# A change to a kernel

A Trainium2 kernel in Tile. Each change is traced through the code before it is run; then its result is given, and at the end why.

## The inputs

From the reference program:

~~~python
D_MODEL = 1024
BATCH = 1
SEQ = 1024
DEPTH = 2
CHUNK = 64
N_A = DEPTH // 2
N_B = DEPTH - N_A
GMLP_BLOCK = 128
GATE_DIM = 2 * D_MODEL
A_GROUPS = 8
A_GROUP_DIM = GATE_DIM // A_GROUPS
B_HEADS = 8
QK_NOPE = 128
QK_ROPE = 64
V_HEAD = 128
Q_LORA = 384
KV_LORA = 256
ROPE_THETA = 10000.0
Q_BLOCK = 128
D_FF = 4 * D_MODEL
EPS = 1e-6
kernel_name = "yoco_gmlp_mla_sqrelu_trunk"
_drawn_inputs = setup_inputs
def setup_inputs(seed: int = 0) -> dict:
    key = jax.random.key(seed)
    ks = jax.random.split(key, 24)
    def nrm(k, shape, fan_in, mult=1.0):
        return jax.random.normal(k, shape, jnp.float32) * (mult * fan_in ** -0.5)
    def gain(k, shape):
        return 1.0 + 0.05 * jax.random.normal(k, shape, jnp.float32)
    x = jax.random.normal(ks[0], (BATCH, SEQ, D_MODEL), jnp.float32)
    offset = jax.random.randint(ks[1], (BATCH, 1), 0, 4096, dtype=jnp.int32)
    positions = offset + jnp.arange(SEQ, dtype=jnp.int32)[None, :]
    return {
        "x": x,
        "positions": positions,
        "norm_mix_g": gain(ks[2], (DEPTH, D_MODEL)),
        "norm_mlp_g": gain(ks[3], (DEPTH, D_MODEL)),
        "a_w_in": nrm(ks[4], (N_A, D_MODEL, 2 * GATE_DIM), D_MODEL),
        "a_ln_v_g": gain(ks[5], (N_A, GATE_DIM)),
        "a_ln_v_b": 0.02 * jax.random.normal(ks[6], (N_A, GATE_DIM), jnp.float32),
        "a_w_s": nrm(ks[7], (N_A, A_GROUPS, GMLP_BLOCK, GMLP_BLOCK), GMLP_BLOCK, 0.5),
        "a_b_s": 1.0 + 0.1 * jax.random.normal(ks[8], (N_A, A_GROUPS, GMLP_BLOCK), jnp.float32),
        "a_w_out": nrm(ks[9], (N_A, GATE_DIM, D_MODEL), GATE_DIM),
        "b_w_q_a": nrm(ks[10], (N_B, D_MODEL, Q_LORA), D_MODEL),
        "b_q_norm_g": gain(ks[11], (N_B, Q_LORA)),
        "b_w_q_b": nrm(ks[12], (N_B, Q_LORA, B_HEADS * (QK_NOPE + QK_ROPE)), Q_LORA),
        "b_w_o": nrm(ks[13], (N_B, B_HEADS * V_HEAD, D_MODEL), B_HEADS * V_HEAD),
        "kv_src_norm_g": gain(ks[14], (D_MODEL,)),
        "kv_w_a": nrm(ks[15], (D_MODEL, KV_LORA + QK_ROPE), D_MODEL),
        "kv_a_norm_g": gain(ks[16], (KV_LORA,)),
        "kv_w_b": nrm(ks[17], (KV_LORA, B_HEADS * (QK_NOPE + V_HEAD)), KV_LORA),
        "mlp_w1": nrm(ks[18], (DEPTH, D_MODEL, D_FF), D_MODEL),
        "mlp_w2": nrm(ks[19], (DEPTH, D_FF, D_MODEL), D_FF, 0.5),
        "final_norm_g": gain(ks[20], (D_MODEL,)),
    }
def setup_inputs(seed=0):
    import zlib
    import numpy as np
    out = dict(_drawn_inputs(seed))
    spreads = {}
    factors = {'a_ln_v_g': 4.544,
     'a_ln_v_b': 8.0,
     'b_q_norm_g': 8.0,
     'kv_src_norm_g': 5.178,
     'kv_a_norm_g': 5.189}
    for name, (base, spread) in spreads.items():
        noise = np.random.default_rng([zlib.crc32(name.encode()), seed]).standard_normal(out[name].shape)
        drawn = base * np.exp(spread * noise) if base else spread * noise
        out[name] = __import__('jax').numpy.asarray(drawn.astype(out[name].dtype))
    for name, factor in factors.items():
        out[name] = (out[name] * factor).astype(out[name].dtype)
    return out
~~~

## The kernel

This version passes the check below. Parts that the changes do not touch are left out, as marked.

~~~python
import math
from contextlib import ExitStack
import concourse.bass as bass
import concourse.tile as tile
from concourse import mybir
from concourse.masks import make_identity
from concourse._compat import with_exitstack
F32 = mybir.dt.float32
F32R = mybir.dt.float32r
I32 = mybir.dt.int32
BF16 = mybir.dt.bfloat16
AF = mybir.ActivationFunctionType
# ... lines 13 to 16 left out
P = 128
S = 1024
D = 1024
NT = S // P
NK = D // P
GATE = 2 * D
GROUPS = 8
BLK = 128
H = 8
DN = 128
DR = 64
DV = 128
QL = 384
KVL = 256
DFF = 4 * D
EPS = 1e-6
THETA = 10000.0
CHUNK = 64
NEG = -3.0e38
N_SLOT = 31
N_W = 6
# ... lines 38 to 44 stand in the diff
    pi = Fraction(314159265358979323846264338327950288419716939937510, 10 ** 50)
    rest = 1 / (2 * pi)
    out = []
    for _ in range(n):
# ... lines 49 to 55 left out
def trunk_kernel(ctx: ExitStack, tc: tile.TileContext, ins, out):
    nc = tc.nc
    cpool = ctx.enter_context(tc.tile_pool(name="cpool", bufs=1))
    act = ctx.enter_context(tc.tile_pool(name="act", bufs=N_SLOT))
    wp = ctx.enter_context(tc.tile_pool(name="wp", bufs=N_W))
    wrp = ctx.enter_context(tc.tile_pool(name="wrp", bufs=N_WR))
    stp = ctx.enter_context(tc.tile_pool(name="stp", bufs=N_ST))
# ... lines 63 to 66 left out
    def nm(s):
        uid[0] += 1
        return f"{s}{uid[0]}"
    def slot(shape, dt, name):
        return act.tile(shape, dt, tag="s", name=nm(name))
    def wslot(shape, dt, name):
        return wp.tile(shape, dt, tag="w", name=nm(name))
    def t2(shape, name, dt=F32):
        return t2p.tile(shape, dt, tag="t2", name=nm(name))
    def ps(name):
        return psp.tile([P, 512], F32, tag="ps", name=nm(name))
    def flat(ap):
        return ap.rearrange("p a b -> p (a b)")
    tmp = t2([P, 2, P], "tmp0")
    make_identity(nc, tmp[:, 0])
    identr = cpool.tile([P, P], F32R, name="identr")
    nc.vector.tensor_copy(identr, tmp[:, 0])
    nc.vector.memset(tmp[:, 1], 1.0)
    onesr = cpool.tile([P, P], F32R, name="onesr")
# ... lines 86 to 97 stand in the diff
        ("lng", ins["a_ln_v_g"][0], 16), ("lnb", ins["a_ln_v_b"][0], 16),
        ("final", ins["final_norm_g"], 8), ("src", ins["kv_src_norm_g"], 8),
# ... lines 100 to 116 stand in the diff
    def rsqrt(dst, src, mult, n):
        xx = cpool.tile([P, 8], F32, tag="rs_x", bufs=2, name=nm("rsx"))[:, :n]
        ii = cpool.tile([P, 8], I32, tag="rs_i", bufs=2, name=nm("rsi"))[:, :n]
        aa = cpool.tile([P, 8], F32, tag="rs_a", bufs=2, name=nm("rsa"))[:, :n]
        yy = cpool.tile([P, 8], F32, tag="rs_y", bufs=2, name=nm("rsy"))[:, :n]
# ... lines 122 to 131 stand in the diff
            nc.tensor.matmul(p[:, t:t + 1], lhsT=ssq[:, (4 * j + t) * P:(4 * j + t + 1) * P], rhs=ones[:, 0:1],
                             start=True, stop=True)
        return p[:, 0:4]
    def bcast_rows(dst, col, j):
        pp = ps("bcp")
        for t in range(4):
            dg = cpool.tile([P, P], F32, tag="dg", bufs=2, name=nm("dg"))
            nc.vector.tensor_scalar(dg, ident, col[:, 4 * j + t:4 * j + t + 1], None, op0=ALU.mult)
            nc.tensor.matmul(pp[:, t * P:(t + 1) * P], lhsT=ones, rhs=dg, start=True, stop=True)
        nc.vector.tensor_copy(dst[:, j * 512:(j + 1) * 512], pp)
    def split(hi, lo, src):
        nc.scalar.copy(hi, src)
        nc.vector.tensor_tensor(lo, src, hi.bitcast(F32), op=ALU.subtract)
    def split_gain(hi, lo, src, g):
        nc.scalar.mul(hi, src, g)
        nc.vector.scalar_tensor_tensor(lo, src, g, hi.bitcast(F32), op0=ALU.mult, op1=ALU.subtract)
    PASSES = ((0, 0), (0, 1), (1, 0))
    def quarter(raw):
        q = []
        for p in range(4):
            x = slot([P, 2, 512], F32R, "xq")
# ... lines 153 to 161 stand in the diff
        return w
    def prod(o, w, xq, first):
        for p in range(4):
            for ip, (wi, xi) in enumerate(PASSES):
                nc.tensor.matmul(o, lhsT=w[:, wi, p, :], rhs=xq[p][:, xi, :],
                                 start=first and p == 0 and ip == 0, stop=p == 3 and ip == 2,
                                 skip_group_check=True)
    def load_rows(src, k_par, csl, pool=None):
        shape = [P, 4, csl.stop - csl.start]
        r = slot(shape, F32, "wr") if pool == "s" else wrp.tile(shape, F32, tag="wr", name=nm("wr"))
        nc.sync.dma_start(r, src[k_par][:, :, csl])
# ... lines 173 to 192 stand in the diff
        A11, A21, A12, A22 = R[0][:, :, lo], R[0][:, :, hi], R[1][:, :, lo], R[1][:, :, hi]
        w1 = w_piece(A11)
        S1 = stp.tile([P, 4, P], F32, tag="st", name=nm("S1"))
        nc.gpsimd.tensor_tensor(S1, A21, A22, op=ALU.add)
        S2 = stp.tile([P, 4, P], F32, tag="st", name=nm("S2"))
        nc.gpsimd.tensor_tensor(S2, S1, A11, op=ALU.subtract)
        nc.gpsimd.tensor_tensor(A21, A11, A21, op=ALU.subtract)
# ... lines 200 to 206 left out
        nc.gpsimd.tensor_tensor(S2, A12, S2, op=ALU.subtract)
# ... lines 208 to 224 left out
    h_d = [scratch(1, f"h_d{i}")[0] for i in range(4)]
    y_d = [scratch(4, f"y_d{i}") for i in range(2)]
    g_d = scratch(2, "g_d")
    o_d = scratch(1, "o_d")
    NF = DR // 2
    cosT = cpool.tile([P, NT, NF], F32, name="cosT")
    sinT = cpool.tile([P, NT, NF], F32, name="sinT")
    def rope_tables():
# ... lines 233 to 243 left out
        it = t2([P, 2, NT * NF], "rope_i", I32)
        rr = t2([P, NT * NF], "rope_r", F32R)
        ang, lo, acc, f = (fr[:, i] for i in range(4))
# ... lines 247 to 252 left out
        hi = rr.bitcast(F32)
        nc.vector.tensor_tensor(lo, ang, hi, op=ALU.subtract)
# ... lines 255 to 269 left out
        nc.vector.tensor_scalar(f, acc, 0.25, None, op0=ALU.add)
        wrap(f)
        nc.scalar.activation(flat(sinT), acc, AF.Sin, scale=2.0 * math.pi)
        nc.scalar.activation(flat(cosT), f, AF.Sin, scale=2.0 * math.pi)
    def rope(dst, src, t0, nt, nh):
        c = cosT[:, t0:t0 + nt, :].unsqueeze(2).broadcast_to([P, nt, nh, NF])
        s = sinT[:, t0:t0 + nt, :].unsqueeze(2).broadcast_to([P, nt, nh, NF])
        x1, x2 = src[:, :, :, 0:NF], src[:, :, :, NF:DR]
        for (p1, p2, op, d) in ((x1, x2, ALU.subtract, dst[:, :, :, 0:NF]), (x2, x1, ALU.add, dst[:, :, :, NF:DR])):
            tt = t2([P, 2, nt, nh, NF], "rt")
            nc.vector.tensor_tensor(tt[:, 0], p1, c, op=ALU.mult)
            nc.vector.tensor_tensor(tt[:, 1], p2, s, op=ALU.mult)
            nc.vector.tensor_tensor(d, tt[:, 0], tt[:, 1], op=op)
    ssx = cpool.tile([P, NT], F32, name="ssx")
# ... lines 284 to 321 stand in the diff
            for t in range(4):
                oo = o[t // 2][:, (t % 2) * 256:(t % 2 + 1) * 256]
                for p in range(4):
                    for ip, (wi, xi) in enumerate(((0, 0), (1, 0), (0, 1))):
# ... lines 326 to 330 left out
        def v_out(V, m, j, psum=None):
            for t in range(4):
                src = V[:, t, :] if psum is None else psum[t // 2][:, (t % 2) * 256:(t % 2 + 1) * 256]
# ... lines 334 to 346 left out
        S1 = wslot([P, 4, 256], F32, "vS1")
        nc.gpsimd.tensor_tensor(S1, R[1, 0], R[1, 1], op=ALU.add)
# ... lines 349 to 353 left out
        nc.gpsimd.tensor_tensor(S1, S1, R[0, 0], op=ALU.subtract)
# ... lines 355 to 358 left out
        nc.gpsimd.tensor_tensor(R[0, 0], R[0, 0], R[1, 0], op=ALU.subtract)
# ... lines 360 to 363 left out
        tok_prod(a, R[1, 1], X0[4], False)
        v_out(slot([P, 4, 256], F32, "V"), 1, 0, a)
        nc.gpsimd.tensor_tensor(S1, R[0, 1], S1, op=ALU.subtract)
        tok_prod(c, S1, X0[3], False)
# ... lines 368 to 373 stand in the diff
    rstd = cpool.tile([P, NT], F32, name="rstd")
    rsqrt(rstd, mv[:, :, 1], 1.0, NT)
    def spatial(g):
        wsb = cpool.tile([P, 2, P], F32, tag="wsb", bufs=2, name=nm("wsb"))
# ... lines 378 to 384 left out
        for part in range(2):
            nc.tensor.matmul(wps[:, P:2 * P], lhsT=onesr, rhs=wsT[:, part], start=part == 0, stop=part == 1)
        B2 = cpool.tile([P, 2, P], F32, tag="B2", bufs=2, name=nm("B2"))
        for m in range(2):
            nc.vector.scalar_tensor_tensor(B2[:, m, :], wps[:, P:2 * P], gain("lnb", 2 * g + m), wsb[:, 1],
                                           op0=ALU.mult, op1=ALU.add)
# ... lines 391 to 397 stand in the diff
        V = []
        for j in range(2):
            v = slot([P, 4, 256], F32, "V")
            nc.sync.dma_start(v, v_d[g, j])
# ... lines 402 to 405 left out
        def gate(m, j, u, in_psum):
            sl = slice(j * 512, (j + 1) * 512)
            if in_psum:
                src, u = u, t2([P, 512], "u")
# ... lines 410 to 416 left out
            for t in range(4):
                for ip, (vi, wi) in enumerate(PASSES):
                    nc.tensor.matmul(pv[:, t * P:(t + 1) * P], lhsT=vh[:, vi, t, :], rhs=wsT[:, wi, :],
                                     start=ip == 0, stop=ip == 2)
            sv = t2([P, 4, P], "sv")
# ... lines 422 to 442 stand in the diff
            def loadB(i, j):
                B[i, j] = []
                for pp in range(2):
# ... lines 446 to 513 stand in the diff
        if (i, p) == (0, 0):
            nc.scalar.activation(ssq[:, sl], hn, AF.Square)
        else:
            sq = t2([P, 512], "sq")
            nc.scalar.activation(sq, hn, AF.Square)
            nc.gpsimd.tensor_tensor(ssq[:, sl], ssq[:, sl], sq, op=ALU.add)
    def collector(gname):
        ssq = cpool.tile([P, S], F32, tag="ssq", name=nm("ssq"))
        order = {}
        def after(i, j, p, hn, x):
            if gname is None:
                nc.scalar.copy(x, hn)
            else:
                nc.scalar.mul(x, hn, gain(gname, 2 * p + i))
            first = order.setdefault(j, (i, p))
# ... lines 529 to 642 stand in the diff
                    t = 2 * q + t2_
# ... lines 644 to 662 stand in the diff
        w = [stp.tile(shape, F32R, tag="st", name=nm(name)) for _ in range(2)]
        split(w[0], w[1], r)
        return w
    def project(w, T, name):
        res = []
        for j in range(2):
            o = ps(name + "p")
            for k in range(len(T)):
                for ip, (wi, xi) in enumerate(PASSES):
                    nc.tensor.matmul(o, lhsT=w[wi][:, k, :], rhs=T[k][j][:, xi, :],
                                     start=k == 0 and ip == 0, stop=k == len(T) - 1 and ip == 2)
            x = slot([P, 2, 512], F32R, name)
# ... lines 675 to 684 stand in the diff
            for i in range(2):
                t = 2 * tp + i
                for k in range(2):
                    for ip, (wi, xi) in enumerate(((0, 0), (1, 0), (0, 1))):
                        nc.tensor.matmul(o[:, i * 256:(i + 1) * 256],
                                         lhsT=ckvT[k][t // 4][:, xi, (t % 4) * P:(t % 4 + 1) * P], rhs=flat(wv[k][wi]),
                                         start=k == 0 and ip == 0, stop=k == 1 and ip == 2)
            v = slot([P, 2, 2, 2 * DV], F32R, "vt")
# ... lines 693 to 707 stand in the diff
            ti = slice((i % 4) * P, (i % 4 + 1) * P)
            qp = qh[:, i * P:(i + 1) * P]
            ql = qt[i // 4]
            ops = [(ql[:, 0, ti], kt, 0), (ql[:, 0, ti], kt, 1), (ql[:, 1, ti], kt, 0), (qp, kpe, 0), (qp, kpe, 1)]
# ... lines 712 to 723 left out
            pr = wrp.tile([P, S], F32, tag="wr", name=nm("prob"))
            for c, n in chunks:
                nc.scalar.activation(pr[:, c * 512:c * 512 + n], sc[c][:, 0:n], AF.Exp, bias=mx[:, 2:3], scale=scale,
                                     accum_out=mx[:, 3 + c:4 + c])
            if len(chunks) > 1:
                nc.vector.tensor_tensor(mx[:, 3:4], mx[:, 3:4], mx[:, 4:5], op=ALU.add)
# ... lines 730 to 741 stand in the diff
            blocks = [(0, 0), (0, 1), (1, 0), (1, 1)] if g < jp else [(0, 0), (0, 1), (1, 1)]
            for n, (b, ii) in enumerate(blocks):
                kb = 2 * g + b
                nc.tensor.transpose(pt[:, n * P:(n + 1) * P], prob[ii][:, kb * P:(kb + 1) * P], ident)
            n = len(blocks) * P
# ... lines 747 to 752 stand in the diff
            c0 = 256 * (kb % 2)
            for ip, (vi, pi) in enumerate(PASSES):
                nc.tensor.matmul(po[:, q0:256], lhsT=vt[kb // 2][:, vi, kb % 2, vsl],
                                 rhs=PT[kb // 2][:, pi, c0:c0 + 256 - q0],
# ... lines 757 to 759 left out
        of = ofs[h, jp // 2]
        nc.scalar.copy(of[0][:, (jp % 2) * 256:(jp % 2 + 1) * 256], po[:, :256])
        of[1] += 1
# ... lines 763 to 790 stand in the diff
    count = [0, 0]
    def after4(i, j, p, hn, x):
        nc.scalar.mul(x, hn, gain("final", 2 * p + i))
        pt = ps("fin")
# ... lines 795 to 801 left out
        if count[j] == NK:
            rj = rf4[:, 4 * j:4 * j + 4]
# ... lines 804 to 832 left out
~~~

## The check

Each version is built for the chip and then run in the instruction-level simulator with its race detector on. The run must end, and the outputs must be finite and agree with the reference within bounds. A version can fail by a data race, a semaphore race, a deadlock, NaN or inf, wrong values, a read of memory that it has not written, or a refusal by the build. The simulator fills memory that was never written with NaN and refuses most reads of bytes that still belong to an earlier tile. Tile gives a tile its slot at its first write; tiles of one tag take their slots in the order in which the code first writes them, while other ready work may be reordered; a deadlock over slots is found when the kernel is built. The race detector takes semaphore waits and drains, with what follows from them, as order. Queue order serves between TensorE's matmuls and transposes, except in the row-tile case below; on another engine it does not order a compute instruction's write after an earlier compute instruction's read, whatever the distance. It also counts as data races, when nothing orders them, two engines on one PSUM bank and 32-partition quadrant, reads included; two matmuls from different row tiles of one tiling mode into one bank and quadrant; and two Pool instructions in which different Q7 cores both read or both write the same 16 partitions, the cores being counted from each operand's start partition. A wait on an engine's compute instruction covers its earlier compute instructions. Most reads of SBUF or PSUM bytes last written under another tensor's name are refused, padding included.

## Change 1, to the kernel above

~~~diff
--- before.py
+++ after.py
@@ -38,7 +38,6 @@
 N_WR = 4
 N_ST = 4
 N_T2 = 7
-JP_ORDER = (0, 1, 2, 3)
 def _inv_2pi_pieces(n):
     import numpy as np
     from fractions import Fraction
@@ -86,12 +85,6 @@
     nc.vector.tensor_copy(onesr, tmp[:, 1])
     ident = identr.bitcast(F32)
     ones = onesr.bitcast(F32)
-    xin = ins["x"].rearrange("o (t p) d -> (o t) p d", p=P)
-    xt = []
-    for t in range(4):
-        xx = slot([P, D], F32, "x")
-        nc.sync.dma_start(xx, xin[t])
-        xt.append(xx)
     rows = [
         ("mix0", ins["norm_mix_g"][0], 8), ("mix1", ins["norm_mix_g"][1], 8),
         ("mlp0", ins["norm_mlp_g"][0], 8), ("mlp1", ins["norm_mlp_g"][1], 8),
@@ -100,17 +93,28 @@
         ("qn", ins["b_q_norm_g"][0], 3), ("kvn", ins["kv_a_norm_g"], 2),
     ]
     nrow = sum(n for _, _, n in rows)
-    grow = t2([nrow, P], "grow")
+    gT = cpool.tile([P, nrow], F32, name="gT")
     gcol = {}
     r0 = 0
     for name, ap, n in rows:
-        nc.scalar.dma_start(grow[r0:r0 + n, :], ap.rearrange("(r p) -> r p", p=P))
         gcol[name] = r0
         r0 += n
-    gT = cpool.tile([P, nrow], F32, name="gT")
-    gps = ps("gps")
-    nc.tensor.transpose(gps[:, :nrow], grow, ident[:nrow, :nrow])
-    nc.vector.tensor_copy(gT, gps[:, :nrow])
+    def load_gains(part):
+        grow = t2([nrow, P], "grow")
+        n0 = n1 = gcol[part[0][0]]
+        for name, ap, n in part:
+            nc.scalar.dma_start(grow[n1 - n0:n1 - n0 + n, :], ap.rearrange("(r p) -> r p", p=P))
+            n1 += n
+        gps = ps("gps")
+        nc.tensor.transpose(gps[:, :n1 - n0], grow[:n1 - n0], ident[:n1 - n0, :n1 - n0])
+        nc.vector.tensor_copy(gT[:, n0:n1], gps[:, :n1 - n0])
+    xin = ins["x"].rearrange("o (t p) d -> (o t) p d", p=P)
+    xt = []
+    for t in range(4):
+        xx = slot([P, D], F32, "x")
+        nc.sync.dma_start(xx, xin[t])
+        xt.append(xx)
+    load_gains(rows[:1])
     def gain(name, k):
         c = gcol[name] + k
         return gT[:, c:c + 1]
@@ -122,10 +126,10 @@
         nc.vector.tensor_scalar(xx, src, mult, EPS, op0=ALU.mult, op1=ALU.add)
         nc.vector.tensor_scalar(ii, xx.bitcast(I32), 1, None, op0=ALU.logical_shift_right)
         nc.vector.tensor_scalar(yy.bitcast(I32), ii, -1.0, float(0x5F3759DF), op0=ALU.mult, op1=ALU.add)
-        for it in range(4):
+        for it in range(3):
             nc.vector.scalar_tensor_tensor(aa, yy, -0.5, xx, op0=ALU.mult, op1=ALU.mult)
             nc.vector.tensor_tensor(aa, aa, yy, op=ALU.mult)
-            nc.vector.scalar_tensor_tensor(dst if it == 3 else yy, aa, 1.5, yy, op0=ALU.add, op1=ALU.mult)
+            nc.vector.scalar_tensor_tensor(dst if it == 2 else yy, aa, 1.5, yy, op0=ALU.add, op1=ALU.mult)
     def tok_sums(ssq, j, name):
         p = ps(name)
         for t in range(4):
@@ -153,9 +157,9 @@
             split(x[:, 0], x[:, 1], raw[p // 2][:, p % 2])
             q.append(x)
         return q
-    def tsum(dst, a, b, op):
-        for x, y, z in zip(dst, a, b):
-            nc.vector.tensor_tensor(flat(x), flat(y), flat(z), op=op)
+    def tsum(dst, a, b, op, engines=None):
+        for x, y, z, e in zip(dst, a, b, engines or (nc.vector, nc.vector)):
+            e.tensor_tensor(flat(x), flat(y), flat(z), op=op)
     def w_piece(src):
         w = wslot([P, 2, 4, P], F32R, "w")
         split(w[:, 0], w[:, 1], src)
@@ -173,20 +177,32 @@
         return r
     def by_parity(w):
         return w.rearrange("(p i q) c -> i q p c", i=2, q=P)
-    def resident(raw, flip):
-        B = {(a, b): raw[(a ^ flip, b ^ flip)] for a in range(2) for b in range(2)}
-        X = {1: quarter(B[0, 0])}
-        tsum(B[0, 0], B[0, 1], B[0, 0], ALU.subtract)
-        X[5] = quarter(B[0, 0])
-        tsum(B[0, 0], B[1, 1], B[0, 0], ALU.subtract)
-        X[6] = quarter(B[0, 0])
-        X[3] = quarter(B[1, 1])
-        tsum(B[0, 1], B[1, 1], B[0, 1], ALU.subtract)
-        X[7] = quarter(B[0, 1])
-        X[2] = quarter(B[1, 0])
-        tsum(B[0, 0], B[1, 0], B[0, 0], ALU.subtract)
-        X[4] = quarter(B[0, 0])
-        return X
+    TENG = (nc.vector, nc.gpsimd)
+    class Resident:
+        def __init__(self, raw, flip):
+            self.raw, self.flip = raw, flip
+            self.B, self.X = None, {}
+        def __getitem__(self, n):
+            f, raw = self.flip, self.raw
+            if n not in self.X:
+                if n in (1, 2, 3):
+                    self.X[n] = quarter(raw[{1: (f, f), 2: (1 - f, f), 3: (1 - f, 1 - f)}[n]])
+                    return self.X[n]
+                if self.B is None:
+                    self.B = {(a, b): raw[(a ^ f, b ^ f)] for a in range(2) for b in range(2)}
+                B = self.B
+                if n == 5:
+                    T1 = [slot([P, 2, 512], F32, "T1") for _ in range(2)]
+                    tsum(T1, B[0, 1], B[0, 0], ALU.subtract, TENG)
+                    B[0, 0] = T1
+                elif n == 6:
+                    tsum(B[0, 0], B[1, 1], B[0, 0], ALU.subtract, TENG)
+                elif n == 7:
+                    tsum(B[0, 1], B[1, 1], B[0, 1], ALU.subtract, TENG)
+                elif n == 4:
+                    tsum(B[0, 0], B[1, 0], B[0, 0], ALU.subtract, TENG)
+                self.X[n] = quarter(B[0, 1] if n == 7 else B[0, 0])
+            return self.X[n]
     def pair_block(X, R, finish):
         lo, hi = slice(0, P), slice(P, 2 * P)
         a, c = ps("a"), ps("c")
@@ -284,38 +300,56 @@
     rx = cpool.tile([P, NT], F32, name="rx")
     rbc = cpool.tile([P, S], F32, tag="rbc", name="rbc_u")
     raw0 = {}
-    for j in range(2):
-        if j == 1:
-            xt = []
-            for t in range(4, NT):
-                xx = slot([P, D], F32, "x")
-                nc.sync.dma_start(xx, xin[t])
-                xt.append(xx)
+    def x_half(j, xt):
         for i in range(2):
             raw0[i, j] = [slot([P, 2, 512], F32, "xr") for _ in range(2)]
             for pp in range(2):
-                hr = slot([P, 2, 512], F32, "hr")
                 for p2 in range(2):
                     k = 2 * (2 * pp + p2) + i
                     pt = ps("xtp")
                     for t in range(4):
                         nc.tensor.transpose(pt[:, t * P:(t + 1) * P], xt[t][:, k * P:(k + 1) * P], ident)
-                    nc.scalar.mul(raw0[i, j][pp][:, p2], pt, gain("mix0", k))
-                    nc.vector.tensor_copy(hr[:, p2], pt)
-                nc.scalar.dma_start(h_d[0][i, j, pp], hr)
+                    if p2 == 0:
+                        nc.scalar.copy(raw0[i, j][pp][:, p2], pt)
+                    else:
+                        nc.vector.tensor_copy(raw0[i, j][pp][:, p2], pt)
+    def x_keep(j):
+        for i in range(2):
+            for pp in range(2):
+                nc.sync.dma_start(h_d[0][i, j, pp], raw0[i, j][pp])
+    def x_norm(j, xt):
         for t in range(4):
             junk = t2([P, D], "junk", BF16)
             nc.scalar.activation(junk, xt[t], AF.Square, accum_out=ssx[:, 4 * j + t:4 * j + t + 1])
         rsqrt(rx[:, 4 * j:4 * j + 4], ssx[:, 4 * j:4 * j + 4], 1.0 / D, 4)
-        bcast_rows(rbc, rx, j)
-    X0 = resident(raw0, 0)
     w_in = by_parity(ins["a_w_in"][0])
+    def in_rows(a, csl):
+        r = load_rows(w_in, a, csl)
+        g = gT[:, gcol["mix0"] + a:gcol["mix0"] + 8:2].unsqueeze(2).broadcast_to([P, 4, 256])
+        nc.gpsimd.tensor_tensor(r, r, g, op=ALU.mult)
+        return r
+    def v_rows(g2, m, a):
+        c0 = GATE + g2 * 512 + m * 256
+        return in_rows(a, slice(c0, c0 + 256))
+    R_v = {(m, a): v_rows(0, m, a) for a, m in ((0, 0), (1, 0))}
+    xt2 = []
+    for t in range(4, NT):
+        xx = slot([P, D], F32, "x")
+        nc.sync.dma_start(xx, xin[t])
+        xt2.append(xx)
+    R_v.update({(m, a): v_rows(0, m, a) for a, m in ((0, 1), (1, 1))})
+    x_half(0, xt)
+    X0 = Resident(raw0, 0)
+    X0[1], X0[2]
+    x_keep(0)
+    x_half(1, xt2)
+    x_keep(1)
+    x_norm(0, xt)
+    x_norm(1, xt2)
     v_d = dpool.tile([GROUPS, 2, P, 4, 256], F32, name="v_d")
     stats = cpool.tile([P, NT, GROUPS, 6], F32, name="stats")
     for g2 in range(GROUPS // 2):
-        c0 = GATE + g2 * 512
-        R = {(m, a): load_rows(w_in, a, slice(c0 + m * 256, c0 + (m + 1) * 256))
-             for a, m in ((0, 0), (1, 0), (0, 1), (1, 1))}
+        R = R_v if g2 == 0 else {(m, a): v_rows(g2, m, a) for a, m in ((0, 0), (1, 0), (0, 1), (1, 1))}
         def tok_prod(o, src, xq, first):
             w = [wslot([P, 4, 256], F32R, "wv") for _ in range(2)]
             split(w[0], w[1], src)
@@ -368,6 +402,10 @@
         for q in range(2):
             nc.vector.tensor_tensor(V12[:, 2 * q:2 * q + 2], bank(c[q]), V12[:, 2 * q:2 * q + 2], op=ALU.add)
         v_out(V12, 0, 1)
+        if g2 == 0:
+            load_gains(rows[1:])
+    for j in range(2):
+        bcast_rows(rbc, rx, j)
     mv = cpool.tile([P, NT, 2], F32, name="mv")
     for t in range(NT):
         nc.vector.bn_aggr(mv[:, t, :], stats[:, t].rearrange("p g s -> p (g s)"))
@@ -391,7 +429,7 @@
         return wsT, B2
     spat = [spatial(0)]
     for g in range(GROUPS):
-        R = [load_rows(w_in, a, slice(g * 256, (g + 1) * 256)) for a in range(2)]
+        R = [in_rows(a, slice(g * 256, (g + 1) * 256)) for a in range(2)]
         wsT, B2 = spat.pop(0)
         if g + 1 < GROUPS:
             spat.append(spatial(g + 1))
@@ -422,21 +460,18 @@
             nc.vector.scalar_tensor_tensor(
                 sv, pv.rearrange("p (a b) -> p a b", b=P), gain("lng", 2 * g + m),
                 B2[:, m, :].unsqueeze(1).broadcast_to([P, 4, P]), op0=ALU.mult, op1=ALU.add)
-            nc.gpsimd.tensor_tensor(u, u, flat(sv), op=ALU.mult)
+            nc.vector.tensor_tensor(u, u, flat(sv), op=ALU.mult)
             nc.scalar.dma_start(g_d[g // 4, m, j, g % 4 // 2][:, g % 2], u)
         pair_block(X0, R, gate)
-    def down(y, nch, wsrc, hprev, hnext, scale_bc, after):
+    def down(y, nch, wsrc, hprev, hnext, after, order=(1, 2, 5, 6, 7, 4, 3)):
         acc = {(i, j): [slot([P, 2, 512], F32, "acc") for _ in range(2)] for i in range(2) for j in range(2)}
-        def fin(i, j, p):
-            x = acc[i, j][p // 2][:, p % 2]
-            if scale_bc is not None:
-                nc.vector.tensor_tensor(x, x, scale_bc[:, j * 512:(j + 1) * 512], op=ALU.mult)
-            hn = t2([P, 512], "hn")
-            nc.sync.dma_start(hn, hprev[i, j, p // 2][:, p % 2])
-            nc.vector.tensor_tensor(hn, hn, x, op=ALU.add)
-            if hnext is not None:
-                nc.scalar.dma_start(hnext[i, j, p // 2][:, p % 2], hn)
-            after(i, j, p, hn, x)
+        waiting = []
+        def load_acc(i, j):
+            for pp in range(2):
+                nc.sync.dma_start(acc[i, j][pp], hprev[i, j, pp])
+        def flush():
+            while waiting:
+                after(*waiting.pop(0))
         for ch in range(nch):
             wk = by_parity(wsrc[ch * 1024:(ch + 1) * 1024])
             B, R = {}, []
@@ -446,68 +481,74 @@
                     r = slot([P, 2, 512], F32, "yr")
                     nc.sync.dma_start(r, y[ch, i, j, pp])
                     B[i, j].append(r)
+            def loadR(m):
+                R.append([load_rows(wk, a, slice(m * 256, (m + 1) * 256), "s" if m >= 2 else None) for a in range(2)])
             loadB(0, 0)
-            R.append([load_rows(wk, a, slice(0, 256)) for a in range(2)])
-            loadB(1, 0)
-            for m in range(1, 4):
-                R.append([load_rows(wk, a, slice(m * 256, (m + 1) * 256), "s" if m >= 2 else None) for a in range(2)])
-            loadB(0, 1)
+            loadR(0)
+            if ch == 0:
+                load_acc(0, 0)
+            loadR(1)
+            loadB(*((1, 0) if order[1] == 2 else (0, 1)))
+            loadR(2)
+            loadR(3)
+            if ch == 0:
+                load_acc(1, 1)
+                load_acc(0, 1)
+            loadB(*((0, 1) if order[1] == 2 else (1, 0)))
             loadB(1, 1)
+            if ch == 0:
+                load_acc(1, 0)
             lo, hi = slice(0, P), slice(P, 2 * P)
             a = [ps("da") for _ in range(4)]
             def put(i, j, m, src, last):
                 x = acc[i, j][m // 2][:, m % 2]
-                if ch == 0 and (i, j, m) not in seen:
-                    nc.scalar.copy(x, src)
-                    seen.add((i, j, m))
+                flush()
+                if last and ch == nch - 1:
+                    hn = t2([P, 512], "hn")
+                    nc.vector.tensor_tensor(hn, src, x, op=ALU.add)
+                    if hnext is not None:
+                        nc.scalar.dma_start(hnext[i, j, m // 2][:, m % 2], hn)
+                    waiting.append((i, j, m, hn, x))
                 else:
                     nc.vector.tensor_tensor(x, src, x, op=ALU.add)
-                if last and ch == nch - 1:
-                    fin(i, j, m)
-            if ch == 0:
-                seen = set()
-            xq = quarter(B[0, 0])
-            for m in range(4):
-                prod(a[m], w_piece(R[m][0][:, :, lo]), xq, True)
-                put(0, 0, m, a[m], False)
-            xq = quarter(B[1, 0])
-            for m in range(4):
-                b = ps("db")
-                prod(b, w_piece(R[m][1][:, :, lo]), xq, True)
-                put(0, 0, m, b, True)
-            tsum(B[0, 0], B[0, 1], B[0, 0], ALU.subtract)
-            xq = quarter(B[0, 0])
-            for m in range(4):
-                A11, A21, A12, A22 = R[m][0][:, :, lo], R[m][0][:, :, hi], R[m][1][:, :, lo], R[m][1][:, :, hi]
-                S1 = stp.tile([P, 4, P], F32, tag="st", name=nm("S1"))
-                nc.gpsimd.tensor_tensor(S1, A21, A22, op=ALU.add)
-                nc.gpsimd.tensor_tensor(A21, A11, A21, op=ALU.subtract)
-                nc.gpsimd.tensor_tensor(A11, S1, A11, op=ALU.subtract)
-                nc.gpsimd.tensor_tensor(A12, A12, A11, op=ALU.subtract)
-                c = ps("dc")
-                prod(c, w_piece(S1), xq, True)
-                put(1, 1, m, c, False)
-                put(0, 1, m, c, False)
-            tsum(B[0, 0], B[1, 1], B[0, 0], ALU.subtract)
-            xq = quarter(B[0, 0])
-            for m in range(4):
-                prod(a[m], w_piece(R[m][0][:, :, lo]), xq, False)
-                put(0, 1, m, a[m], False)
-            tsum(B[0, 1], B[1, 1], B[0, 1], ALU.subtract)
-            xq = quarter(B[0, 1])
-            for m in range(4):
-                prod(a[m], w_piece(R[m][0][:, :, hi]), xq, False)
-                put(1, 1, m, a[m], True)
-            tsum(B[1, 0], B[1, 0], B[0, 0], ALU.subtract)
-            xq = quarter(B[1, 0])
-            for m in range(4):
-                prod(a[m], w_piece(R[m][1][:, :, hi]), xq, False)
-                put(1, 0, m, a[m], True)
-            xq = quarter(B[1, 1])
-            for m in range(4):
-                c = ps("dc")
-                prod(c, w_piece(R[m][1][:, :, lo]), xq, True)
-                put(0, 1, m, c, True)
+            for n in order:
+                if n == 5:
+                    tsum(B[0, 0], B[0, 1], B[0, 0], ALU.subtract)
+                elif n == 6:
+                    tsum(B[0, 0], B[1, 1], B[0, 0], ALU.subtract)
+                elif n == 7:
+                    tsum(B[0, 1], B[1, 1], B[0, 1], ALU.subtract)
+                elif n == 4:
+                    tsum(B[1, 0], B[1, 0], B[0, 0], ALU.subtract)
+                xq = quarter(B[{2: (1, 0), 7: (0, 1), 4: (1, 0), 3: (1, 1)}.get(n, (0, 0))])
+                for m in range(4):
+                    A11, A21, A12, A22 = R[m][0][:, :, lo], R[m][0][:, :, hi], R[m][1][:, :, lo], R[m][1][:, :, hi]
+                    if n == 5:
+                        S1 = stp.tile([P, 4, P], F32, tag="st", name=nm("S1"))
+                        nc.gpsimd.tensor_tensor(S1, A21, A22, op=ALU.add)
+                        nc.gpsimd.tensor_tensor(A21, A11, A21, op=ALU.subtract)
+                        nc.gpsimd.tensor_tensor(A11, S1, A11, op=ALU.subtract)
+                    elif n == 3:
+                        nc.gpsimd.tensor_tensor(A12, A12, A11, op=ALU.subtract)
+                    w = w_piece({1: A11, 2: A12, 6: A11, 7: A21, 4: A22, 3: A12}.get(n) if n != 5 else S1)
+                    o = a[m] if n in (1, 6, 7, 4) else ps("dc")
+                    prod(o, w, xq, n not in (6, 7, 4))
+                    if n == 1:
+                        put(0, 0, m, o, False)
+                    elif n == 2:
+                        put(0, 0, m, o, True)
+                    elif n == 5:
+                        put(1, 1, m, o, False)
+                        put(0, 1, m, o, False)
+                    elif n == 6:
+                        put(0, 1, m, o, False)
+                    elif n == 7:
+                        put(1, 1, m, o, True)
+                    elif n == 4:
+                        put(1, 0, m, o, True)
+                    else:
+                        put(0, 1, m, o, True)
+        flush()
         return acc
     def squares(ssq, i, j, p, hn):
         sl = slice(j * 512, (j + 1) * 512)
@@ -529,114 +570,131 @@
             squares(ssq, *((0, j, 0) if first == (i, p) else (1, j, 1)), hn)
         return ssq, after
     ssq1, after1 = collector("mlp0")
-    raw1 = down(g_d, 2, ins["a_w_out"][0], h_d[0], h_d[1], None, after1)
+    raw1 = down(g_d, 2, ins["a_w_out"][0], h_d[0], h_d[1], after1)
     def mlp(l, raw, ssq, hprev, hnext, after):
         w1 = by_parity(ins["mlp_w1"][l])
-        X = resident(raw, 1)
-        rb = None
+        X = Resident(raw, 1)
+        r2 = cpool.tile([P, NT], F32, tag="r2", bufs=1, name=nm("r2"))
+        rb = cpool.tile([P, S], F32, tag="rbc", name=nm("rbc"))
         for f in range(DFF // 256):
             R = [load_rows(w1, a ^ 1, slice(f * 256, (f + 1) * 256)) for a in range(2)]
             def relu2(m, b, z, in_psum):
                 j = b ^ 1
-                if in_psum:
-                    src, z = z, t2([P, 512], "y")
-                    nc.scalar.activation(z, src, AF.Relu)
-                    nc.scalar.activation(z, z, AF.Square)
-                else:
-                    nc.vector.scalar_tensor_tensor(z, z, 0.0, z, op0=ALU.max, op1=ALU.mult)
-                nc.scalar.dma_start(y_d[l][f // 4, m, j, f % 4 // 2][:, f % 2], z)
+                rj = rb[:, j * 512:(j + 1) * 512]
+                if f == 0 and (m, b) == (0, 1):
+                    for q in range(2):
+                        rq = r2[:, 4 * q:4 * q + 4]
+                        nc.vector.tensor_scalar(rq, tok_sums(ssq, q, "tsum"), 1.0 / D, EPS, op0=ALU.mult, op1=ALU.add)
+                        nc.vector.reciprocal(rq, rq)
+                        bcast_rows(rb, r2, q)
+                y = t2([P, 512], "y")
+                nc.vector.tensor_tensor(y, z, rj, op=ALU.mult)
+                nc.vector.scalar_tensor_tensor(y, z, 0.0, y, op0=ALU.max, op1=ALU.mult)
+                nc.scalar.dma_start(y_d[l][f // 4, m, j, f % 4 // 2][:, f % 2], y)
             pair_block(X, R, relu2)
-            if f == 0:
-                r2 = cpool.tile([P, NT], F32, tag="r2", bufs=1, name=nm("r2"))
-                rb = cpool.tile([P, S], F32, tag="rbc", name=nm("rbc"))
-                for j in range(2):
-                    rj = r2[:, 4 * j:4 * j + 4]
-                    nc.vector.tensor_scalar(rj, tok_sums(ssq, j, "tsum"), 1.0 / D, EPS, op0=ALU.mult, op1=ALU.add)
-                    nc.vector.reciprocal(rj, rj)
-                    bcast_rows(rb, r2, j)
-        return down(y_d[l], 4, ins["mlp_w2"][l], hprev, hnext, rb, after)
+        return down(y_d[l], 4, ins["mlp_w2"][l], hprev, hnext, after)
+    rope_tables()
     ssq2, after2 = collector(None)
     raw2 = mlp(0, raw1, ssq1, h_d[1], h_d[2], after2)
-    rope_tables()
     rh = cpool.tile([P, NT], F32, name="rh")
     X2 = {}
-    for j in range(2):
-        rsqrt(rh[:, 4 * j:4 * j + 4], tok_sums(ssq2, j, "sums2"), 1.0 / D, 4)
-        for i in range(2):
-            X2[i, j] = quarter(raw2[i, j])
-    def latent(wsrc, gname, cols, nlat, tag):
-        wt = []
-        for k in range(NK):
-            r = t2([P, cols], tag + "wr")
-            nc.sync.dma_start(r, wsrc[k * P:(k + 1) * P, :])
-            w = slot([P, 2, cols], F32R, tag + "w")
-            split_gain(w[:, 0], w[:, 1], r, gain(gname, k))
-            wt.append(w)
-        raw = [slot([P, 2, cols], F32, tag + "raw") for _ in range(NT // 2)]
-        ss = cpool.tile([P, NT], F32, name=tag + "ss")
-        rl = cpool.tile([P, NT], F32, name=tag + "rl")
-        for t in range(NT):
-            j, tt = t // 4, t % 4
-            o = ps("lps")[:, :cols]
+    class Latent:
+        def __init__(self, wsrc, gname, cols, nlat, gn, tag, place):
+            self.cols, self.nlat, self.gn, self.tag = cols, nlat, gn, tag
+            self.wt = []
             for k in range(NK):
-                for ip, (wi, xi) in enumerate(((0, 0), (1, 0), (0, 1))):
-                    nc.tensor.matmul(o, lhsT=X2[k % 2, j][k // 2][:, xi, tt * P:(tt + 1) * P], rhs=wt[k][:, wi, :],
-                                     start=k == 0 and ip == 0, stop=k == NK - 1 and ip == 2)
-            rr = raw[t // 2][:, t % 2, :]
-            nc.scalar.mul(rr, o, rh[:, t:t + 1])
-            junk = t2([P, QL], "junk")
-            nc.scalar.activation(junk[:, :nlat], rr[:, :nlat], AF.Square, accum_out=ss[:, t:t + 1])
-            if tt == 3:
-                rsqrt(rl[:, 4 * j:4 * j + 4], ss[:, 4 * j:4 * j + 4], 1.0 / nlat, 4)
-        return raw, rl
-    def latent_T(raw, rl, nlat, gn, tag):
-        T = [[None, None] for _ in range(nlat // P)]
-        for j in range(2):
+                r = t2([P, cols], tag + "wr")
+                nc.sync.dma_start(r, wsrc[k * P:(k + 1) * P, :])
+                w = {"wr": lambda: wrp.tile([P, 2, cols], F32R, tag="wr", name=nm("wl")),
+                     "w": lambda: wslot([P, 2, cols], F32R, "wl"),
+                     "s": lambda: slot([P, 2, cols], F32R, "wl")}[place[k]]()
+                split_gain(w[:, 0], w[:, 1], r, gain(gname, k))
+                self.wt.append(w)
+            self.ss = cpool.tile([P, NT], F32, name=tag + "ss")
+            self.rl = cpool.tile([P, NT], F32, name=tag + "rl")
+            self.raw = {}
+            self.T = [[None, None] for _ in range(nlat // P)]
+        def rows(self, j):
+            cols, nlat = self.cols, self.nlat
+            for tt in range(4):
+                t = 4 * j + tt
+                if tt % 2 == 0:
+                    self.raw[t // 2] = slot([P, 2, cols], F32, self.tag + "raw")
+                o = ps("lps")[:, :cols]
+                for k in range(NK):
+                    for ip, (wi, xi) in enumerate(((0, 0), (1, 0), (0, 1))):
+                        nc.tensor.matmul(o, lhsT=X2[k % 2, j][k // 2][:, xi, tt * P:(tt + 1) * P],
+                                         rhs=self.wt[k][:, wi, :],
+                                         start=k == 0 and ip == 0, stop=k == NK - 1 and ip == 2)
+                rr = self.raw[t // 2][:, t % 2, :]
+                nc.scalar.mul(rr, o, rh[:, t:t + 1])
+                junk = t2([P, QL], "junk")
+                nc.scalar.activation(junk[:, :nlat], rr[:, :nlat], AF.Square, accum_out=self.ss[:, t:t + 1])
+        def finish(self, j):
+            nlat = self.nlat
+            rsqrt(self.rl[:, 4 * j:4 * j + 4], self.ss[:, 4 * j:4 * j + 4], 1.0 / nlat, 4)
             for t in range(4 * j, 4 * j + 4):
-                rr = raw[t // 2][:, t % 2, :nlat]
-                nc.vector.tensor_scalar(rr, rr, rl[:, t:t + 1], None, op0=ALU.mult)
+                rr = self.raw[t // 2][:, t % 2, :nlat]
+                nc.vector.tensor_scalar(rr, rr, self.rl[:, t:t + 1], None, op0=ALU.mult)
             for k in range(nlat // P):
                 pt = ps("ltp")
                 for t in range(4):
                     tb = 4 * j + t
-                    nc.tensor.transpose(pt[:, t * P:(t + 1) * P], raw[tb // 2][:, tb % 2, k * P:(k + 1) * P], ident)
-                T[k][j] = slot([P, 2, 512], F32R, tag + "T")
-                split_gain(T[k][j][:, 0], T[k][j][:, 1], pt, gain(gn, k))
-        return T
-    kvraw, kvrl = latent(ins["kv_w_a"], "src", KVL + DR, KVL, "kv")
-    qraw, qrl = latent(ins["b_w_q_a"][0], "mix1", QL, QL, "q")
-    ckvT = latent_T(kvraw, kvrl, KVL, "kvn", "kv")
+                    nc.tensor.transpose(pt[:, t * P:(t + 1) * P], self.raw[tb // 2][:, tb % 2, k * P:(k + 1) * P], ident)
+                self.T[k][j] = x = slot([P, 2, 512], F32R, self.tag + "T")
+                split_gain(x[:, 0], x[:, 1], pt, gain(self.gn, k))
     kpe = []
-    for j in range(2):
+    def rope_key(raw, j):
         kr = t2([P, 4, 1, DR], "kr")
         for q in range(2):
-            rope(kr[:, 2 * q:2 * q + 2], kvraw[2 * j + q][:, :, KVL:KVL + DR].unsqueeze(2), 4 * j + 2 * q, 2, 1)
+            rope(kr[:, 2 * q:2 * q + 2], raw[2 * j + q][:, :, KVL:KVL + DR].unsqueeze(2), 4 * j + 2 * q, 2, 1)
         kh = t2([P, 4, 2, DR], "kh", F32R)
         kl = t2([P, 4, 2, DR], "kl", F32R)
         for d in range(2):
             nc.vector.tensor_copy(kh[:, :, d, :], kr[:, :, 0, :])
             nc.vector.tensor_tensor(kl[:, :, d, :], kr[:, :, 0, :], kh[:, :, d, :].bitcast(F32), op=ALU.subtract)
+        return kh, kl
+    def rope_key_T(kx):
         kp = slot([P, 2, 512], F32R, "kpe")
-        for part, kx in ((0, kh), (1, kl)):
+        for part in range(2):
             pt = ps("kpt")
             for i in range(4):
-                nc.tensor.transpose(pt[:, i * P:(i + 1) * P].bitcast(F32R), flat(kx[:, i]), identr)
+                nc.tensor.transpose(pt[:, i * P:(i + 1) * P].bitcast(F32R), flat(kx[part][:, i]), identr)
             nc.vector.tensor_copy(kp[:, part], pt)
         kpe.append(kp)
-    cqT = latent_T(qraw, qrl, QL, "qn", "q")
+    kv = Latent(ins["kv_w_a"], "src", KVL + DR, KVL, "kvn", "kv", ["wr"] * 4 + ["w"] * 4)
+    for i in range(2):
+        X2[i, 0] = quarter(raw2[i, 0])
+    rsqrt(rh[:, 0:4], tok_sums(ssq2, 0, "sums2"), 1.0 / D, 4)
+    kv.rows(0)
+    lq = Latent(ins["b_w_q_a"][0], "mix1", QL, QL, "qn", "q", ["w"] * 2 + ["s"] * 6)
+    for i in range(2):
+        X2[i, 1] = quarter(raw2[i, 1])
+    lq.rows(0)
+    rsqrt(rh[:, 4:8], tok_sums(ssq2, 1, "sums2"), 1.0 / D, 4)
+    kv.rows(1)
+    kx = rope_key(kv.raw, 0)
+    kv.finish(0)
+    rope_key_T(kx)
+    lq.rows(1)
+    kx = rope_key(kv.raw, 1)
+    kv.finish(1)
+    rope_key_T(kx)
+    lq.finish(0)
+    ckvT, cqT = kv.T, lq.T
     wqb = ins["b_w_q_b"][0].rearrange("(k p) (h c) -> p k h c", p=P, c=DN + DR)
     wkvb = ins["kv_w_b"].rearrange("(k p) (h c) -> p k h c", p=P, c=DN + DV)
-    def rope_queries(hh):
-        w = []
-        for k in range(3):
-            r = t2([P, 4, DR], "wqr")
-            nc.sync.dma_start(r, wqb[:, k, 4 * hh:4 * hh + 4, DN:DN + DR])
-            ww = t2([P, 2, 4 * DR], "wqp", F32R)
-            split(ww[:, 0], ww[:, 1], flat(r))
-            w.append(ww)
-        qpe = [slot([P, S], F32R, "qpe") for _ in range(4)]
-        for j in range(2):
-            qq = []
+    class RopeQueries:
+        def __init__(self, hh):
+            wa, wb = wslot([P, 2, 2, 4 * DR], F32R, "wqp"), wslot([P, 2, 2, 4 * DR], F32R, "wqp")
+            self.w = [wa[:, 0], wa[:, 1], wb[:, 0]]
+            for k in range(3):
+                r = t2([P, 4, DR], "wqr")
+                nc.sync.dma_start(r, wqb[:, k, 4 * hh:4 * hh + 4, DN:DN + DR])
+                split(self.w[k][:, 0], self.w[k][:, 1], flat(r))
+            self.out = [slot([P, S], F32R, "qpe") for _ in range(4)]
+        def rotate(self, j):
+            self.qq = []
             for q in range(2):
                 o = ps("qpps")
                 for t2_ in range(2):
@@ -644,19 +702,19 @@
                     for k in range(3):
                         for ip, (wi, xi) in enumerate(((0, 0), (1, 0), (0, 1))):
                             nc.tensor.matmul(o[:, t2_ * 256:(t2_ + 1) * 256], lhsT=cqT[k][j][:, xi, t * P:(t + 1) * P],
-                                             rhs=w[k][:, wi, :], start=k == 0 and ip == 0, stop=k == 2 and ip == 2)
+                                             rhs=self.w[k][:, wi, :], start=k == 0 and ip == 0, stop=k == 2 and ip == 2)
                 rot = t2([P, 2, 4, DR], "rot")
                 rope(rot, o.rearrange("p (a b c) -> p a b c", a=2, b=4), 4 * j + 2 * q, 2, 4)
                 qx = slot([P, 2, 4, 2, DR], F32R, "qx")
                 for t2_ in range(2):
                     split(qx[:, t2_, :, 0, :], qx[:, t2_, :, 1, :], rot[:, t2_])
-                qq.append(qx)
+                self.qq.append(qx)
+        def turn(self, j):
             for h in range(4):
                 pt = ps("qpt")
                 for t in range(4):
-                    nc.tensor.transpose(pt[:, t * P:(t + 1) * P].bitcast(F32R), flat(qq[t // 2][:, t % 2, h]), identr)
-                nc.vector.tensor_copy(qpe[h][:, j * 512:(j + 1) * 512], pt)
-        return qpe
+                    nc.tensor.transpose(pt[:, t * P:(t + 1) * P].bitcast(F32R), flat(self.qq[t // 2][:, t % 2, h]), identr)
+                nc.vector.tensor_copy(self.out[h][:, j * 512:(j + 1) * 512], pt)
     def small_w(src, shape, name):
         r = t2(shape, name + "r")
         nc.sync.dma_start(r, src)
@@ -675,10 +733,9 @@
             split(x[:, 0], x[:, 1], o)
             res.append(x)
         return res
-    def values(hp):
-        wv = []
-        for k in range(2):
-            wv.append(small_w(wkvb[:, k, 2 * hp:2 * hp + 2, DN:DN + DV], [P, 2, DV], "wv"))
+    def values_w(hp):
+        return [small_w(wkvb[:, k, 2 * hp:2 * hp + 2, DN:DN + DV], [P, 2, DV], "wv") for k in range(2)]
+    def values(wv):
         vt = []
         for tp in range(NT // 2):
             o = ps("vvps")
@@ -693,15 +750,14 @@
             split(v[:, 0], v[:, 1], o.rearrange("p (a b) -> p a b", b=256))
             vt.append(v)
         return vt
-    def keys(h):
-        return project(small_w(wkvb[:, :, h, 0:DN], [P, 2, DN], "wk"), ckvT, "kt")
-    def queries(h):
-        return project(small_w(wqb[:, :, h, 0:DN], [P, 3, DN], "wq"), cqT, "qt")
+    def keys_w(h):
+        return small_w(wkvb[:, :, h, 0:DN], [P, 2, DN], "wk")
+    def queries_w(h):
+        return small_w(wqb[:, :, h, 0:DN], [P, 3, DN], "wq")
     scale = float(DN + DR) ** -0.5
-    def scores(h, jp):
+    def scores(h, jp, prob, half):
         kt, qt, qh = kts[h], qts[h], qpe[h]
-        prob = []
-        for i in (2 * jp, 2 * jp + 1):
+        for i in (2 * jp + half,):
             nk = (i + 1) * P
             chunks = [(c, min(512, nk - c * 512)) for c in range((nk + 511) // 512)]
             sc = [ps("sc") for _ in chunks]
@@ -730,12 +786,8 @@
             nc.vector.reciprocal(mx[:, 5:6], mx[:, 3:4])
             nc.vector.tensor_scalar(pr[:, :nk], pr[:, :nk], mx[:, 5:6], None, op0=ALU.mult)
             prob.append(pr)
-        return prob
     ofs = {}
-    def mix(h, jp, prob):
-        vt = vts[h // 2]
-        nkb = 2 * jp + 2
-        vsl = slice((h % 2) * DV, (h % 2 + 1) * DV)
+    def turn(jp, prob):
         PT = []
         for g in range(jp + 1):
             pt = ps("ptp")
@@ -747,6 +799,11 @@
             x = wslot([P, 2, 512], F32R, "PT")
             split(x[:, 0, :n], x[:, 1, :n], pt[:, :n])
             PT.append(x)
+        return PT
+    def mix(h, jp, PT):
+        vt = vts[h // 2]
+        nkb = 2 * jp + 2
+        vsl = slice((h % 2) * DV, (h % 2 + 1) * DV)
         po = ps("po")
         for kb in range(nkb):
             q0 = P if kb == nkb - 1 else 0
@@ -763,28 +820,57 @@
         if of[1] == 2:
             nc.scalar.dma_start(o_d[0, h % 2, jp // 2, h // 4][:, h // 2 % 2], of[0])
     kts, qts, vts, qpe = {}, {}, {}, []
-    vts[0] = values(0)
-    kts[0] = keys(0)
-    qpe += rope_queries(0)
-    qts[0] = queries(0)
-    steps = [(h, jp) for h in range(H) for jp in JP_ORDER]
-    prob = {steps[0]: scores(*steps[0])}
+    vts[0] = values(values_w(0))
+    kts[0] = project(keys_w(0), ckvT, "kt")
+    lq.finish(1)
+    rq = RopeQueries(0)
+    qpe += rq.out
+    rq.rotate(0)
+    kts[1] = project(keys_w(1), ckvT, "kt")
+    rq.turn(0)
+    rq.rotate(1)
+    qts[0] = project(queries_w(0), cqT, "qt")
+    rq.turn(1)
+    steps = [(h, jp) for h in range(H) for jp in range(NT // 2)]
+    prob = {st: [] for st in steps}
+    scores(*steps[0], prob[steps[0]], 0)
+    scores(*steps[0], prob[steps[0]], 1)
+    w = {}
     for n, (h, jp) in enumerate(steps):
         at = n % 4
-        if n + 1 < len(steps):
-            prob[steps[n + 1]] = scores(*steps[n + 1])
-        mix(h, jp, prob.pop((h, jp)))
+        nxt = steps[n + 1] if n + 1 < len(steps) else None
+        if nxt:
+            scores(*nxt, prob[nxt], 0)
+        PT = turn(jp, prob.pop((h, jp)))
+        if nxt:
+            scores(*nxt, prob[nxt], 1)
+        mix(h, jp, PT)
         if h + 1 < H:
             if at == 0:
-                kts[h + 1] = keys(h + 1)
-                if h == 2:
-                    qpe += rope_queries(1)
-            if at == 1:
-                qts[h + 1] = queries(h + 1)
+                if h > 0:
+                    w["k"] = keys_w(h + 1)
+                w["q"] = queries_w(h + 1)
+            elif at == 1:
+                if h > 0:
+                    kts[h + 1] = project(w["k"], ckvT, "kt")
                 if h % 2 == 1:
-                    vts[h // 2 + 1] = values(h // 2 + 1)
+                    w["v"] = values_w(h // 2 + 1)
+            elif at == 2:
+                qts[h + 1] = project(w["q"], cqT, "qt")
+                if h % 2 == 1:
+                    vts[h // 2 + 1] = values(w["v"])
+        if h == 1 and at == 3:
+            rq = RopeQueries(1)
+            qpe += rq.out
+            rq.rotate(0)
+        elif h == 2 and at == 1:
+            rq.turn(0)
+        elif h == 2 and at == 3:
+            rq.rotate(1)
+        elif h == 3 and at == 0:
+            rq.turn(1)
     ssq3, after3 = collector("mlp1")
-    raw3 = down(o_d, 1, ins["b_w_o"][0], h_d[2], h_d[3], None, after3)
+    raw3 = down(o_d, 1, ins["b_w_o"][0], h_d[2], h_d[3], after3, (1, 5, 2, 6, 7, 4, 3))
     ot = {}
     ssq4 = cpool.tile([P, S], F32, tag="ssq", name="ssq4")
     rf4 = cpool.tile([P, NT], F32, name="rf4")
~~~

### Trace

1. Hunks in order.
- `JP_ORDER` removed.
- `x` loads moved; `load_gains(part)` fills `gT` in two parts through `grow` (t2) and `gps` (ps).
- `rsqrt`: three Newton trips.
- `tsum` takes engines; `resident` becomes lazy `Resident`, with new `T1` slots and GpSimd subtracts.
- `x_half` copies unscaled x; `x_keep` stores `raw0`; the mix0 gain moves into `in_rows`; `R_v` prefetch takes four `wr` tiles.
- `load_gains(rows[1:])` after `g2 == 0`; `bcast_rows(rbc, rx, j)` moved below the `g2` loop.
- `gate` multiply moves to VectorE.
- `down`: `acc` preloaded from `hprev`, `waiting`/`flush`, `order`.
- `mlp`: `rb` made inside `relu2` and applied there.
- `rope_tables()` earlier; `Latent`, `rope_key`, `RopeQueries`; weight loads split from projections; `scores` per half; `turn` split from `mix`; new step schedule.

2. `load_gains`. Rows: mix0 0-7, mix1 8, mlp0 16, mlp1 24, lng 32, lnb 48, final 64, src 72, qn 80, kvn 83, `nrow` 85. The first call writes `grow[0:8]` and reads `grow[:8]`; the second has `n0 = 8`, writes `grow[0:77]`, and fills `gT[:, 8:85]`. Until the second call only mix0 is read among printed lines: `gT[:, a:8:2]` gives four columns 2p+a, which matches the row order `(p i q)` of `by_parity`. `lnb` is first read in `spatial(0)`, after the loop.

3. `rsqrt`. The seed is within about 3.5 %. Each trip maps e to about 1.5e²: 1.8e-3, 5e-6, 4e-11. Three trips reach fp32 rounding, and `dst` is written at `it == 2`.

4. `Resident` for `X0`. `X0[1], X0[2]` read only `raw[0,0]` and `raw[1,0]`, both made by `x_half(0, xt)`. `self.B` is formed at the first of 5, 6, 7, 4, after `x_half(1, xt2)`. The values need 5 before 6 before 4, and 5 before 7 (7 overwrites `B[0,1]`). The weight sums `S1`, `S1 - R[0,0]`, `R[0,0] - R[1,0]` in the printed lines suggest 5, 6, 7, then `X0[4]`, `X0[3]`; the lines that ask for 5, 6, 7 are left out. `x_keep` is traced before any in-place `tsum`, so the store takes plain x. GpSimd operands are SBUF, 128 partitions from 0.

5. Who reads `rbc` before it is written? With the old code `raw0` held x times gain and not `rx`, so `rx` is applied later. `rx` is written by `x_norm` before the `g2` loop. `rbc` is now written after that loop. In `v_out` tokens lie on partitions, where a column of `rx` fits; its body is left out, and no printed line reads `rbc` inside the loop.

6. `down` values. Old result: hprev + scale·sum. New: `acc` starts as hprev and each `put` adds. All four `load_acc` are traced before the first `put`. Final puts: (0,0) at n=2, (1,1) at 7, (1,0) at 4, (0,1) at 3, as before. `A12 - A11` moves to n=3: `A11` holds S2 since n=5 and `A12` is read raw at n=2, earlier in both orders. In order (1,5,2,…) step 5 leaves `B[1,0]` and `A12` alone. `after` runs one `put` late; `hn` is released at the next `flush`, and the last `flush()` precedes `return acc`. The matmul accumulation in `a[m]` keeps `first` only at n=1.

7. `down` slots, tag `s`, 31. `acc` 8, `B` 8, `R[2]`, `R[3]` 4, `xq` 4: 24, not counting what `after4` may hold in its left-out lines. At chunk ch+1 the write order is `B[0,0]` (2), `wr` rows, `B[1,0]`; `wr` and `s` tiles of chunk ch free after its step 3, which needs nothing from ch+1. At ch=0 the previous `X` tiles free without help from `down`. PSUM: `a` 4 plus one `dc` plus `after4`'s `fin`.

8. `mlp` scaling. `y = z·rj`, then `max(z,0)·y` = relu(z)²·r², with `r2` = 1/(mean+EPS), as the old `scale_bc` gave. Is `rb` written before the first read? It is filled only at `f == 0 and (m, b) == (0, 1)`, so that call must be the first `finish`. The lines of `pair_block` that call `finish` are left out. In this scheme the candidates are C11 = P1+P2 and the sums on `a`; `down` finishes (0,0) first, and `X0[1], X0[2]` is prefetched for the `g2` loop. In `pair_block`, the printed order is `w1`, `S1`, `S2`, `A21`, and `S2 = A12 - S2` later, which needs `A12` raw; the order of `finish` cannot be formed. The suspicion stays open. Each `relu2` instruction has at most one PSUM input.

9. Tags with one buffer. `rbc`: `rb` is first written after the last `gate` of the earlier phase. `ssq`: `ssq1` is now last read at f=0, before `ssq2`'s first write in `down`.

10. `Latent` slots. A weight tile is 2·320·4 = 2560 B or 2·384·4 = 3072 B, below the 4096 B of `wr`, `w` and `s` tiles. `wr` holds 4 of 4, `w` holds 4+2 of 6. Tag `s` in write order: `raw2` 8; `X2[·,0]` +8, `acc[·,0]` free 4: 12; kv raw +2: 14; q weights +6: 20; `X2[·,1]` +8 −4: 24; q raw +2: 26, after which `X2[·,0]` frees 8: 18; kv raw 20; `kv.finish(0)` +2, `kpe` +1, peak 23. Never above 26. t2: `kh`, `kl`, `kr`, one `tt` stay below 7.

11. Does `kv.finish` spoil the rope key? It scales only `:nlat`; `rope_key` reads `KVL:KVL+DR`. `rh[:, 4:8]` is written before `kv.rows(1)`. `cqT` is the list `lq.T`, completed by `lq.finish(1)` before `rq.rotate(1)` and `project(queries_w(0))`.

12. Attention, tag `s`. Lasting: `ckvT` 4, `cqT` 6, `kpe` 2 = 12. At h=1, at=2: `vts[0]` 4, `vts[1]` 4, kt/qt of heads 1 and 2: 8, `qpe[1..3]` 3 = 31; `of` is unseen. `vts[0]` and head 1 are needed through (1,3), whose scores half 1 is traced at at=2, before `mix`, so `kts[1]`, `qts[1]`, `qpe[1]` are already free: 26. At at=3 `vts[0]` frees: 22, `qx` +2; `rq.out` tiles take slots only at `turn(0)`. At (2,1): 12+4+4+`kts[3]` 2+`qpe[2,3]` 2+`qx` 2+4 = 30, with `of` 31 at most. The tiles `out` were created earlier than `kts[3]` but are written later; a slot comes at first write. Tight, not over.

13. Tag `w`, 6. `wa`, `wb` live from (1,3) to `rq.rotate(1)` at (2,3); at jp=3 `turn` needs four `PT`: 6 of 6. `wb[:, 1]` is neither written nor read. Tag `st`, 4: at=0 holds k and q weights (4); at=1 `project` frees k's 2, `values_w` needs 4, but q's 2 stay until at=2. `wv[0]` takes two, `wv[1]` waits. Write order inside `st` is kept, but `project(w["q"])` writes only `s` and `ps` tiles, traced before `values`, so it can run and free them.

14. Correction to step 13: that needs nothing between to block behind `wv[1]`'s split. Its ScalarE copy is traced at at=1, before at=2's scores, but it is not ready without a slot, and other ready work may be reordered. The staging `r` holds one t2 slot of 7 meanwhile. No cycle follows. Tag `wr`: two `prob` of this step plus one next, then the fourth: 4 of 4.

15. Weighing. No printed line gives a certain fault. The riskiest new access is the read of `rj` in `relu2`, covered by `if f == 0 and (m, b) == (0, 1)` if that call comes first, which the left-out lines decide. Next is the over-subscribed `st` tag, closed by `qts[h + 1] = project(w["q"], cqT, "qt")` needing no `st` slot. The forecast is a pass.

Verdict before the run: it passes the check (chance of passing: 66 in 100).

### Result

The version passed the check.

## Why change 1 passed

A near version deadlocked:

~~~text
DeadlockException: Deadlock detected!
Tile wk1925_12706 (needed by I-12708, InstTensorTensor from kernel.py::148) is waiting for a slot of tag 'st' of pool 'stp' (bufs=4); all of that tag's slots are held by wk1924_12705, wqp1894_12576, wqp1896_12581, wqp1898_12586.
If the tiles on a line above must be live at the same time, raise bufs= for their tag or give some of them another tag.
  line 916, in kernel: with tile.TileContext(nc, schedule_with_timeline_sim=True) as tc:
~~~

From that version to this one:

~~~diff
--- before.py
+++ after.py
@@ -687,11 +687,10 @@
     class RopeQueries:
         def __init__(self, hh):
-            self.w = []
+            wa, wb = wslot([P, 2, 2, 4 * DR], F32R, "wqp"), wslot([P, 2, 2, 4 * DR], F32R, "wqp")
+            self.w = [wa[:, 0], wa[:, 1], wb[:, 0]]
             for k in range(3):
                 r = t2([P, 4, DR], "wqr")
                 nc.sync.dma_start(r, wqb[:, k, 4 * hh:4 * hh + 4, DN:DN + DR])
-                ww = stp.tile([P, 2, 4 * DR], F32R, tag="st", name=nm("wqp"))
-                split(ww[:, 0], ww[:, 1], flat(r))
-                self.w.append(ww)
+                split(self.w[k][:, 0], self.w[k][:, 1], flat(r))
             self.out = [slot([P, S], F32R, "qpe") for _ in range(4)]
         def rotate(self, j):
~~~

The easiest place to break was the home of the `RopeQueries` weights. `RopeQueries(1)` is built at `h == 1 and at == 3`, and its weights live until `rq.rotate(1)` at `h == 2 and at == 3`. The rule comes from the check's description: a slot is taken at first write, and tiles of one tag are first written in code order.

The near version kept three `wqp` tiles in `st` (bufs=4). The message lists them with `wk1924`, while `wk1925`, the low half written by `split`, waits. This is likely `keys_w(h + 1)` at h=2: 25 names lie between `wqp1898` and `wk1924`, and the stretch from `RopeQueries(0)` to `keys_w(1)` creates only 15. The cycle closes through `ps`: `queries_w` follows `wk1925` in `st`, `project(w["q"], cqT, "qt")` needs it for its first matmul, and the `qpps` tiles of `rq.rotate(1)`, whose matmuls free `wqp`, come later in `ps`.

The line `wa, wb = wslot(...), wslot(...)` packs the three weights into two tiles of tag `w`. With four `PT` tiles at jp=3 that is 2 + 4 = 6 = `N_W`, and `wb[:, 1]` is untouched. `st` is still asked for six tiles at odd h, but `project(w["q"], cqT, "qt")` precedes `values(w["v"])`, needs no `st` slot, and frees two.

The trace in hindsight. Step 13 decided it: it counted `wa`, `wb` and four `PT` as 6 of 6 in `w`, and with step 14 closed the six-for-four demand on `st`. Step 15 did not rank the place of the `wqp` weights among the main risks, though the near version deadlocked there. Steps 4, 5, 7, 8 and 12 rested on left-out lines: the order of `X0` requests, `v_out`, `after4`, the order of `finish`, and the pool of `of`. The pass settles, for the simulator, that `rb` and `rbc` are written before their first reads and, for the build, that `s` and `st` form no slot cycle. A chip run: not run.

To carry over. When a change splits a helper into phases so that its tiles stay live across other work, list every tile of the same tag first written in that span and count against `bufs`. Where the count is over, check that the reader that frees a slot is not behind the waiting tile through the write order of another tag.
